# A change to a kernel

A Trainium2 kernel in raw Bass. Each change is traced through the code before it is run; then its result is given, and at the end why.

## The inputs

From the reference program:

~~~python
D_MODEL = 1024
BATCH = 1
SEQ = 512
DEPTH = 2
DEC_BATCH = 1
DEC_SEQ = 2048
PAST_LEN = 128
H_A = 6
HEAD_A = 64
A_W = H_A * HEAD_A
LORA_W = 64
LORA_A = 64
DECAY_SCALE = math.exp(-0.5)
H_B = 6
D_NOPE = 64
D_ROPE = 32
D_QK = D_NOPE + D_ROPE
D_V = 64
B_W = H_B * D_V
Q_RANK = 192
KV_RANK = 128
ROPE_THETA = 10000.0
Q_BLOCK = 128
C_GROUPS = 4
C_W = 256
C_GW = C_W // C_GROUPS
CHUNK = 128
D_MIX = A_W + B_W + C_W
CONV_W = 3
A_CONV_COLS = 3 * A_W + 2 * LORA_W + 2 * LORA_A
IN_COLS = A_CONV_COLS + A_W + Q_RANK + KV_RANK + D_ROPE + B_W + 3 * C_W
NORM_EPS = 1e-6
GN_EPS = 64e-5
kernel_name = "hybrid_rwkv7_mla_gmlp_encoder"
_drawn_inputs = setup_inputs
def setup_inputs(seed: int = 0) -> dict:
    key = jax.random.key(seed)
    ks = jax.random.split(key, 32)
    n = lambda i, shape: jax.random.normal(ks[i], shape, jnp.float32)
    D = D_MODEL
    conv_base = jnp.array([0.25, 1.0, 0.25], jnp.float32)[None, :, None]
    return {
        'x_prompt': n(0, (BATCH, SEQ, D)),
        'x_sample': n(1, (DEC_BATCH, DEC_SEQ, D)),
        'c_prompt': n(2, (BATCH, D)),
        'c_sample': n(3, (DEC_BATCH, D)),
        'norm_w': 1.0 + 0.02 * n(4, (DEPTH, D)),
        'ada_w': n(5, (DEPTH, D, 3 * D)) * (0.5 * D ** -0.5),
        'ada_b': 0.1 * n(6, (DEPTH, 3 * D)),
        'w_in': n(7, (DEPTH, D, IN_COLS)) * D ** -0.5,
        'conv_a': conv_base + 0.1 * n(8, (DEPTH, CONV_W, A_CONV_COLS)),
        'decay_w0': 0.5 * n(9, (DEPTH, 2, A_W)),
        'decay_up': n(10, (DEPTH, 2, LORA_W, A_W)) * (0.5 * LORA_W ** -0.5),
        'iclr_a0': 0.5 * n(11, (DEPTH, 2, A_W)),
        'iclr_up': n(12, (DEPTH, 2, LORA_A, A_W)) * (0.5 * LORA_A ** -0.5),
        'k_k': 0.85 + 0.05 * n(13, (DEPTH, A_W)),
        'k_a': 1.0 + 0.05 * n(14, (DEPTH, A_W)),
        'r_k': 0.1 * n(15, (DEPTH, H_A, HEAD_A)),
        'gn_w': 1.0 + 0.02 * n(16, (DEPTH, A_W)),
        'gn_b': 0.02 * n(17, (DEPTH, A_W)),
        'q_norm_w': 1.0 + 0.02 * n(18, (DEPTH, Q_RANK)),
        'w_uq': n(19, (DEPTH, Q_RANK, H_B * D_QK)) * Q_RANK ** -0.5,
        'kv_norm_w': 1.0 + 0.02 * n(20, (DEPTH, KV_RANK)),
        'w_ukv': n(21, (DEPTH, KV_RANK, H_B * (D_NOPE + D_V))) * KV_RANK ** -0.5,
        'qk_q_norm_w': 1.0 + 0.02 * n(22, (DEPTH, D_QK)),
        'qk_k_norm_w': 1.0 + 0.02 * n(23, (DEPTH, D_QK)),
        'sgu_ln_w': 1.0 + 0.02 * n(24, (DEPTH, C_W)),
        'sgu_ln_b': 0.02 * n(25, (DEPTH, C_W)),
        'w_s': n(26, (DEPTH, C_GROUPS, CHUNK, CHUNK)) * (0.5 * CHUNK ** -0.5),
        'b_s': 1.0 + 0.1 * n(27, (DEPTH, C_GROUPS, CHUNK)),
        'w_out': n(28, (DEPTH, D_MIX, D)) * D_MIX ** -0.5,
    }
def setup_inputs(seed=0):
    import zlib
    import numpy as np
    out = dict(_drawn_inputs(seed))
    spreads = {}
    factors = {'norm_w': 3.784,
     'decay_up': 3.206,
     'k_k': 200.0,
     'k_a': 3.819,
     'gn_w': 187.608,
     'gn_b': 190.743,
     'q_norm_w': 26.461,
     'w_uq': 3.477,
     'kv_norm_w': 29.683,
     'qk_q_norm_w': 29.965,
     'qk_k_norm_w': 27.729,
     'sgu_ln_w': 52.528,
     'sgu_ln_b': 48.112,
     'b_s': 12.842}
    for name, (base, spread) in spreads.items():
        noise = np.random.default_rng([zlib.crc32(name.encode()), seed]).standard_normal(out[name].shape)
        drawn = base * np.exp(spread * noise) if base else spread * noise
        out[name] = __import__('jax').numpy.asarray(drawn.astype(out[name].dtype))
    for name, factor in factors.items():
        out[name] = (out[name] * factor).astype(out[name].dtype)
    return out
~~~

## The kernel

This version passes the check below. Parts that the changes do not touch are left out, as marked.

~~~python
import itertools
import math
from contextlib import ExitStack, contextmanager
import numpy as np
import concourse.bass as bass
from concourse import mybir
F32 = mybir.dt.float32
ALU = mybir.AluOpType
ACT = mybir.ActivationFunctionType
AX = mybir.AxisListType
P = 128
D = 1024
KD = D // P
T0, T1 = 512, 2048
T = T0 + T1
G = 512
NG = T // G
TPG = G // P
# ... lines 19 to 23 left out
NCONV = 11
# ... lines 25 to 36 left out
K_ID, K_BD, K_MA, K_KX, K_LV, K_RST, K_HS, K_HT, K_ALL = np.cumsum(
# ... lines 38 to 40 left out
class Uses:
# ... lines 42 to 47 left out
    def bank(self, label):
        return self.base + self.at[label] % self.banks
# ... lines 50 to 58 left out
def stage(nc, names):
    with ExitStack() as ctx:
        sems = [ctx.enter_context(nc.semaphore(f"{n}_{next(STAGES)}")) for n in names.split()]
        with nc.Block() as block:
            yield (block, *sems)
        for s in sems:
            nc.sync.sem_clear(s)
        nc.all_engine_barrier()
class Chain:
# ... lines 68 to 73 left out
    def wait(self, n=None):
        self.eng.wait_ge(self.sem, self.n if n is None else n)
def build(nc, d):
    ctx = ExitStack()
    with ctx:
        def sb(name, shape, c=ctx):
            return c.enter_context(nc.sbuf_tensor(name, shape, F32))
        ps = ctx.enter_context(nc.psum_tensor("ps", [P, 8, 512], F32))
# ... lines 82 to 86 left out
        ident = kc[:, K_ID:K_ID + P]
        sems = [dict(nc=nc, d=d, ps=ps, kc=kc, col=cols[l], amod=amod, eps=eps, ident=ident) for l in range(LAYERS)]
# ... lines 89 to 115 left out
def modulation_columns(v, ps, col, amod, summed):
# ... lines 117 to 119 left out
    v.tensor_tensor(scale, made[:, 1, :, :, :], column(C_ADAB + KD), ALU.add).then_inc(summed, 1)
    v.wait_ge(summed, 1)
    v.scalar_tensor_tensor(scale, scale, 1.0, column(C_NORM), ALU.add, ALU.mult).then_inc(summed, 1)
    v.tensor_tensor(shift, made[:, 0, :, :, :], column(C_ADAB), ALU.add).then_inc(summed, 1)
def feature_projection(l, wf, wt, wt_in, cols, sg, nc, d, ps, kc, col, amod, eps, ident):
    NS, NO = 4, 4
# ... lines 126 to 146 left out
    with ExitStack() as ctx:
# ... lines 148 to 161 left out
        with stage(nc, "x_in zeroed square_sums roots normed filled act_out dve_out edges centre tapped conv kept0 kept1 o0 o1 o2 o3 g0 g1 first0 first1 first2 first3 "
# ... lines 163 to 223 left out
            def _(p):
                def root(g):
                    p.wait_ge(square_sums, TPG * (g + 1))
                    if g:
                        p.wait_ge(normed, TPG * g)
# ... lines 229 to 231 left out
                def edge(g, m):
                    n = NCONV * g + m
                    emptied(p, ("f", g, m))
                    if n >= NS:
                        p.wait_ge(conv, n - NS + 1)
                    if g == 0 and m == 0:
                        p.wait_ge(zeroed, 1)
# ... lines 239 to 243 left out
                    p.tensor_copy(carry[:, (g + 1) % 2, m, :], z[n % NS][:, G:G + 2]).then_inc(edges, 1)
# ... lines 245 to 253 left out
            def _(a):
# ... lines 255 to 283 left out
                if l == 0:
                    a.wait_ge(made, 1)
                    for b in range(2):
                        a.activation(mrows[64:66, 512 * b:512 * (b + 1)], ps[64:66, BANK_M + b, :], ACT.Copy).then_inc(rows_s, 1)
                for g in range(NG):
                    for m in blocks:
                        a.wait_ge(filled, uses.ready(("f", g, m)))
                        b = ps[:, uses.bank(("f", g, m)), :]
                        if m < NCONV:
                            n = NCONV * g + m
                            if n >= NS:
                                a.wait_ge(conv, n - NS + 1)
                                a.wait_ge(edges, n - NS + 1)
                            a.activation(z[n % NS][:, 2:G + 2], b, ACT.Copy).then_inc(act_out, 1)
                        else:
# ... lines 299 to 301 left out
                            a.activation(go[n % 2][:, :], b, ACT.Copy).then_inc(act_out, 1)
# ... lines 303 to 307 left out
            def _(v):
                def normalise(g):
                    v.wait_ge(roots, 2 * g + 2)
                    for j in range(TPG):
                        v.tensor_scalar(x[:, j, :], x[:, j, :], ss[:, 2, j:j + 1], None, ALU.mult).then_inc(normed, 1)
# ... lines 313 to 320 left out
                def side_taps(g, m):
                    n = NCONV * g + m
                    out, src, w = co[n % NO], z[n % NS], width(g)
                    before, after = (col[:, C_CONV + t * NCONV + m:C_CONV + t * NCONV + m + 1] for t in (0, 2))
                    v.wait_ge(centre, n + 1)
                    if g == T0 // G:
                        v.scalar_tensor_tensor(out[:, 0:1], src[:, 0:1], before, out[:, 0:1], ALU.mult, ALU.add)
                        v.scalar_tensor_tensor(out[:, 2:w], src[:, 2:w], before, out[:, 2:w], ALU.mult, ALU.add).then_inc(tapped, 1)
                        v.wait_ge(tapped, n + 1)
                        v.scalar_tensor_tensor(out[:, 1:w], src[:, 3:w + 2], after, out[:, 1:w], ALU.mult, ALU.add).then_inc(conv, 1)
                    else:
                        v.scalar_tensor_tensor(out[:, 0:w], src[:, 0:w], before, out[:, 0:w], ALU.mult, ALU.add).then_inc(tapped, 1)
                        v.wait_ge(tapped, n + 1)
                        v.scalar_tensor_tensor(out[:, 0:w], src[:, 2:w + 2], after, out[:, 0:w], ALU.mult, ALU.add).then_inc(conv, 1)
                v.memset(carry[:, 0, :, :], 0.0).then_inc(zeroed, 1)
# ... lines 336 to 339 left out
                if l == 0:
# ... lines 341 to 344 left out
                    v.wait_ge(turned, 1)
# ... lines 346 to 349 left out
                for g in range(NG):
# ... lines 351 to 357 left out
                    if g == 0:
# ... lines 359 to 361 left out
                        for c in range(2):
                            rows = slice(64 * c, 64 * c + 2)
                            v.tensor_tensor(gr[rows, :], ps[rows, uses.bank(u), :], gb[rows, :], ALU.add).then_inc(dve_out if c else gate_s, 1)
            @block.tensor
            def _(pe):
                if l == 0:
                    pe.wait_ge(consts_in, 16)
                for u in order:
# ... lines 370 to 373 left out
                    if l == 0 and u == ("h", 0, BANK_M):
# ... lines 375 to 380 left out
                        modulation_turned(pe, ps, mrows, ident).then_inc(turned, 1)
                        pe.wait_ge(amod_s, 3)
                    b = ps[:, uses.bank(u), :]
                    if name == "h":
                        if i == 0:
                            pe.wait_ge(normed, TPG * (g + 1))
# ... lines 387 to 393 left out
                    else:
                        for n, (m0, m1) in enumerate(parts):
# ... lines 396 to 402 left out
def token_projection(l, wt, wt_in, nc, d, ps, kc, col, amod, eps, ident):
# ... lines 404 to 437 left out
    with ExitStack() as ctx:
# ... lines 439 to 462 left out
        with stage(nc, "up h_in0 h_in1 h_in2 rk_in0 rk_in1 val_in low_in ga_in z_filled z_out piece_sent0 piece_sent1 piece_sent2 "
                       "ready keys rk squares lora_in silu filled act_out dve_out norms decayed inverse mixed blended scaled_out bonus_out gated "
                       "g_sent dir_sent0 dir_sent1 l_sent m_in solved turned x_sent xt_sent chain") as (
                block, up, h_in0, h_in1, h_in2, rk_in0, rk_in1, val_in, low_in, ga_in, z_filled, z_out, piece_sent0, piece_sent1, piece_sent2,
                ready, keys, rk, squares, lora_in, silu, filled, act_out, dve_out, norms, decayed, inverse, mixed, blended, scaled_out, bonus_out, gated,
                g_sent, dir_sent0, dir_sent1, l_sent, m_in, solved, turned, x_sent, xt_sent, chain):
# ... lines 469 to 476 left out
            @block.sync
            def _(sp):
# ... lines 479 to 521 left out
                def store_inverse(g):
# ... lines 523 to 525 left out
                    sp.wait_ge(turned, g + 1)
# ... lines 527 to 582 left out
            @block.scalar
            def _(a):
                def empty(n):
# ... lines 586 to 589 left out
                    a.activation(st[:, n % NB, 0:c1 - c0], ps[:, tiles.bank(pieces[n]), 0:c1 - c0], ACT.Copy).then_inc(z_out, 1)
                def sigmoid(kind, g, e, m):
# ... lines 592 to 594 left out
                    a.activation(out[:, m, :], ps[:, uses.bank(u), :], ACT.Sigmoid, bias=col[:, c + e * BA + m:c + e * BA + m + 1]).then_inc(act_out, 1)
# ... lines 596 to 600 left out
                def blocks_out(g, e):
                    if g:
                        a.wait_ge(l_sent, 16 * 2 * TPG * g)
                    for pair in range(2):
                        u = ("L", g, e, pair, 1)
                        a.wait_ge(filled, uses.ready(u))
                        b0 = uses.bank(("L", g, e, pair, 0))
                        for n in range(P // SUB):
                            rows = slice(SUB * n, SUB * (n + 1))
                            source = ps[rows, b0:b0 + 2, 0:2 * BA * CH].rearrange("p o (j m c) -> p o j m c", j=2, c=CH)
                            last = a.activation(lst[e][rows, pair, :, :].rearrange("p j (o m c) -> p o j m c", o=2, c=SUB),
                                                source[:, :, :, :, SUB * (n % 2):SUB * (n % 2) + SUB], ACT.Copy)
                        last.then_inc(act_out, 2)
                def turn(g):
                    a.wait_ge(solved, g + 1)
                    a.activation(M[:, :, :].rearrange("p c (h i) -> p c h i", h=2), Z[:, :, :].rearrange("p i (h c) -> p c h i", h=2), ACT.Copy).then_inc(turned, 1)
# ... lines 617 to 621 left out
                for g in range(NG):
# ... lines 623 to 626 left out
                    for b in range(BA):
                        a.activation(kk[:, b, :], rk_in[g % 2][:, BA + b, :], ACT.Copy, scale=col[:, C_KK + b:C_KK + b + 1]).then_inc(keys, 1)
# ... lines 629 to 636 left out
                    a.activation(norm[:, :], ps[0:NR, uses.bank(("norm", g, 0)), :], ACT.Sqrt).then_inc(act_out, 2)
# ... lines 638 to 650 left out
                    for m in range(BA):
                        last = a.activation(ga[:, m, :], ga[:, m, :], ACT.Copy, scale=col[:, C_GNW + m:C_GNW + m + 1])
# ... lines 653 to 662 left out
                    if g:
                        turn(g - 1)
# ... lines 665 to 670 left out
                for n in range(PER * NG + 1, len(pieces)):
                    if n == len(pieces) - 2:
                        turn(NG - 1)
                    empty(n)
            @block.tensor
            def _(pe):
                def project(n):
# ... lines 678 to 684 left out
                    for k in range(KD):
                        last = pe.matmul(ps[:, tiles.bank(pieces[n]), 0:c1 - c0], hT[j % NH][:, k, :], wt[:, k, c0:c1], start=(k == 0), stop=(k == KD - 1))
                    last.then_inc(z_filled, 1)
                def bank_free(u):
# ... lines 689 to 691 left out
                    return ps[:, uses.bank(u), :]
# ... lines 693 to 696 left out
                def blocks(g, e):
                    pe.wait_ge(scaled_out, 2 * g + e + 1)
                    for pair in range(2):
                        bank_free(("L", g, e, pair, 0))
                        bank_free(("L", g, e, pair, 1))
                        b0 = uses.bank(("L", g, e, pair, 0))
# ... lines 703 to 759 left out
            @block.vector
            def _(v):
                ch = Chain(v, chain)
# ... lines 763 to 781 left out
                def direction(g, e):
                    at, before = (1, 0) if e == 0 else (0, 1)
# ... lines 784 to 788 left out
                    now, prev = pw[:, :, :, at:at + CH], pw[:, :, :, before:before + CH]
# ... lines 790 to 795 left out
                    ch.link(scaled(1, c4(r), now))
# ... lines 797 to 806 left out
                def solve(g):
                    v.wait_ge(m_in, 16 * 2 * (g + 1))
                    if g:
                        v.wait_ge(x_sent, 16 * 2 * g)
                        v.wait_ge(turned, g)
# ... lines 812 to 834 left out
                for g in range(NG):
# ... lines 836 to 844 left out
                    for m in range(BA):
                        u = ("bonus", g, m)
                        v.wait_ge(filled, uses.ready(u))
                        v.tensor_tensor(val[:, m, :], ps[:, uses.bank(u), :], val[:, m, :], ALU.mult).then_inc(dve_out, 1)
                    decay_sums(g, 0)
                    for m in range(BA):
                        u = ("inv", g, m)
                        v.wait_ge(filled, uses.ready(u))
                        v.tensor_tensor(kk[:, m, :], ps[:, uses.bank(u), :], kk[:, m, :], ALU.mult).then_inc(dve_out, 1)
# ... lines 854 to 864 left out
def rwkv_scan(l, nc, d, ps, kc, col, amod, eps, ident):
# ... lines 866 to 872 left out
    def fresh(q, e):
        return q in ((0, T0 // P) if e == 0 else (0, T1 // P))
# ... lines 875 to 878 left out
    def step(q):
        nxt = q + 1
        more = nxt < NT
        T = [[("T", nxt, m)] if more else [] for m in range(BA)]
        A = [[("A", nxt, m)] if more else [] for m in range(BA)]
        ys, xts = solve(nxt) if more else ([], [])
        turn = [[("QK", q - 1, n)] if q else [] for n in range(2)]
        out = [("U", q, 0), ("R", q, 0)] + T[0] + T[1] + [("S", q, 0)] + T[2] + [("U", q, 1)] + A[0] + A[1]
        out += [("R", q, 1)] + turn[0] + ([("S", q, 1)] if more else []) + A[2] + turn[1] + [("O", q)]
# ... lines 888 to 891 left out
    order = [("C", 0)] + [("T", 0, m) for m in range(BA)] + [("A", 0, m) for m in range(BA)] + [("KV", 0)]
# ... lines 893 to 896 left out
    by_act = ("T", "Y", "KV", "U0", "W1", "R", "C", "QKV", "QK")
# ... lines 898 to 900 left out
    for n, u in enumerate(order):
# ... lines 902 to 909 left out
        bank_of[u], bank_before[u] = banks[0], [user[b] for b in banks if user[b] is not None]
        for b in banks:
            user[b], used_at[b] = u, n
    with ExitStack() as ctx:
# ... lines 914 to 949 left out
        with stage(nc, "zeroed loaded rows_in0 rows_in1 rows_in2 blocks_in0 blocks_in1 z_in0 z_in1 filled act_out dve_out spread masked pend_m "
                       "o_sent0 o_sent1 chain va_sent qk_sent c_sums c_roots rope_keys squared tables weighted summed roots rotated") as (
                block, zeroed, loaded, rows_in0, rows_in1, rows_in2, blocks_in0, blocks_in1, z_in0, z_in1, filled, act_out, dve_out, spread, masked, pend_m,
                o_sent0, o_sent1, chain, va_sent, qk_sent, c_sums, c_roots, rope_keys, squared, tables, weighted, summed, roots, rotated):
# ... lines 954 to 962 left out
            @block.sync
            def _(sp):
# ... lines 965 to 994 left out
                def store_out(q):
                    wait_for(sp, "O", q)
                    for s in range(2):
                        for p in range(2):
                            e = p ^ s
                            row = e * T + tile(q, e) * P + CH * p
# ... lines 1001 to 1034 left out
            @block.gpsimd
            def _(p):
# ... lines 1037 to 1074 left out
                def head_roots(q):
                    p.wait_ge(summed, q + 1)
# ... lines 1077 to 1084 left out
                turned = wr[:, 0, :, :].rearrange("p s (x f) -> p s x f", x=2)
                signed = wr[:, 1, :, :].rearrange("p s (x f) -> p s x f", x=2)
                p.tensor_scalar(signed[:, :, 0, :], turned[:, :, 1, :], -1.0, None, ALU.mult).then_inc(weighted, 1)
                p.tensor_copy(signed[:, :, 1, :], turned[:, :, 0, :]).then_inc(weighted, 1)
# ... lines 1089 to 1097 left out
            @block.scalar
            def _(a):
# ... lines 1100 to 1112 left out
                a.wait_ge(zeroed, 3)
                c_squares(0)
                for u in order:
# ... lines 1116 to 1120 left out
                    if name == "T":
# ... lines 1122 to 1124 left out
                        a.activation(tok[q % 2][:, :, m, :, :].rearrange("p e k t -> p e (k t)"), pair(u, 512), ACT.Copy).then_inc(act_out, 1)
                    elif name == "Y":
                        (s,) = rest
                        a.activation(Y[s][:, :, :].rearrange("p h i -> p (h i)"), b1[:, 0:HA * CH], ACT.Copy).then_inc(act_out, 1)
                    elif name == "KV":
                        if q >= 2:
                            wait_pe(a, "U0", q - 2)
                        a.activation(kv[q % 2][:, :, :, :].rearrange("p s h i -> p s (h i)"), pair(u, HA * CH), ACT.Copy).then_inc(act_out, 1)
                    elif name == "U0":
                        if q:
                            wait_for(a, "U", q - 1, 1)
                        a.activation(u0[:, :, :, :].rearrange("p s h i -> p s (h i)"), pair(u, HA * CH), ACT.Copy, scale=-1.0).then_inc(act_out, 1)
                    elif name == "W1":
                        if q:
                            wait_pe(a, "U", q - 1, 1)
                        a.activation(w1[:, :, :, :, :].rearrange("p c e m i -> p c (e m i)"), pair(u, HA * CH), ACT.Copy, scale=-1.0).then_inc(act_out, 1)
                    elif name == "R":
# ... lines 1142 to 1144 left out
                        a.activation(o1[:, s, :, :].rearrange("p (o m) i -> p o (m i)", o=2), pair(u, BA * CH), ACT.Copy).then_inc(act_out, 1)
# ... lines 1146 to 1149 left out
                    elif name == "C":
                        if q:
                            wait_pe(a, "QKV", q - 1, 1)
                        else:
                            a.wait_ge(zeroed, 3)
                        a.activation(cT[:, 0, :], b1[:, 0:P], ACT.Copy, scale=col[:, C_QN:C_QN + 1])
                        a.activation(cT[0:QR - P, 1, :], b1[0:QR - P, P:2 * P], ACT.Copy, scale=col[0:QR - P, C_QN + 1:C_QN + 2])
                        a.activation(cT[:, 2, :], b1[:, 2 * P:3 * P], ACT.Copy, scale=col[:, C_KVN:C_KVN + 1]).then_inc(act_out, 1)
                    elif name == "QKV":
# ... lines 1159 to 1162 left out
                        if n == 0:
                            if q >= 2:
                                wait_pe(a, "QK", q - 2, 1)
                            a.activation(qk[:, 0:HB, :].rearrange("p (n h) f -> p n (h f)", n=2), pair(u, 3 * DQK), ACT.Copy, scale=rq).then_inc(act_out, 1)
                        else:
# ... lines 1168 to 1170 left out
                            a.activation(va[:, :, 0:DV].rearrange("p (n h) f -> p n h f", n=2), b[:, :, :, DN:P], ACT.Copy, scale=rkv)
                            a.activation(qk[:, HB:NH2, 0:DN].rearrange("p (n h) f -> p n h f", n=2), b[:, :, :, 0:DN], ACT.Copy, scale=rkv).then_inc(act_out, 1)
                    elif name == "QK":
# ... lines 1174 to 1176 left out
                        a.activation(qT[:, HB * n:HB * (n + 1), :].rearrange("p (k h) t -> p k (h t)", k=2), pair(u, 3 * P)[0:DQK, :, :], ACT.Copy,
                                     scale=col[0:DQK, C_QKW + n:C_QKW + n + 1]).then_inc(act_out, 1)
            @block.vector
            def _(v):
                ch = Chain(v, chain)
                v.memset(S[0][:, :, :, :], 0.0).then_inc(zeroed, 1)
                v.memset(cT[:, :, :], 0.0).then_inc(zeroed, 1)
                v.memset(va[:, :, :], 1.0).then_inc(zeroed, 1)
# ... lines 1185 to 1189 left out
                def head_sums(q):
                    v.wait_ge(squared, q + 1)
                    v.tensor_reduce(sn[:, 0, :], sq, AX.X, ALU.add).then_inc(summed, 1)
# ... lines 1193 to 1196 left out
                def rotate(q):
                    part = qks[q % 2][:, :, DN:DQK]
                    turned = part.rearrange("p h (x f) -> p h x f", x=2)[:, :, ::-1, :]
# ... lines 1200 to 1203 left out
                    ch.link(v.tensor_tensor(rt[:, 1, :, :].rearrange("p h (x f) -> p h x f", x=2), turned,
# ... lines 1205 to 1207 left out
                for u in order:
# ... lines 1209 to 1232 left out
                    elif name == "S":
# ... lines 1234 to 1238 left out
                        else:
                            v.wait_ge(zeroed, 3)
# ... lines 1241 to 1275 left out
            @block.tensor
            def _(pe):
                pe.wait_ge(zeroed, 3)
                for u in order:
# ... lines 1280 to 1285 left out
                    if name == "T":
# ... lines 1287 to 1289 left out
                        for e in range(2):
                            for n, at_ in enumerate((3, 5, 1, 7)):
                                last = pe.transpose(ps[:, b0 + e, n * P:(n + 1) * P], x[:, e, m, at_:at_ + 2, :].rearrange("p k t -> p (k t)"), ident)
# ... lines 1293 to 1315 left out
                    elif name == "KV":
                        wait_for(pe, "A", q, BA - 1)
                        wait_for(pe, "T", q, BA - 1)
                        for s in range(2):
                            for h, (o, m) in enumerate(heads):
# ... lines 1321 to 1358 left out
                    elif name == "O":
                        wait_for(pe, "U", q, 1)
                        for s in range(2):
                            for h, (o, m) in enumerate(heads):
                                for p in range(2):
                                    last = pe.matmul(ps[HALF[p], b0 + s, h * CH:(h + 1) * CH], mt[:, h, s, B_OUT[p], :], t[:, p ^ s, m, p, HALF[o]], start=True, stop=True)
                    elif name == "C":
                        pe.wait_ge(z_in[q % 2], 32 * (q // 2 + 1))
                        pe.transpose(b[:, 0:P], zb[:, q % 2, 0:P], ident)
                        pe.transpose(b[0:QR - P, P:2 * P], zb[:, q % 2, P:QR], ident)
                        last = pe.transpose(b[:, 2 * P:3 * P], zb[:, q % 2, QR:QR + KVR], ident)
# ... lines 1370 to 1381 left out
                    elif name == "QK":
                        (n,) = rest
                        pe.wait_ge(rotated, q + 1)
                        for h in range(HB):
                            last = pe.transpose(ps[0:DQK, b0 + h // 3, (h % 3) * P:(h % 3 + 1) * P], qks[q % 2][:, HB * n + h, :], ident)
                    last.then_inc(filled, 1)
def mla_attention(l, late, late_in, nc, d, ps, kc, col, amod, eps, ident):
    SCALE = DQK ** -0.5
    NSLOT = 1 + T1 // P
    GROUPS = 1 + T1 // G
# ... lines 1392 to 1398 stand in the diff
    LAST_IN_WO = HB - 2 + HB % 2
    def group_of(n):
        h, s = slots[n]
        return GROUPS * h + (1 + (s - 1) // TPG if s else 0)
    last_slot = {group_of(n): n for n in range(NS)}
    exp_count = []
    for h, s in slots:
# ... lines 1406 to 1408 left out
    due, at = [], 0
    while at < len(pairs):
        n, now = len(due), []
        while at < len(pairs) and len(now) < 2 and last_slot[pairs[at][0]] <= n - 2:
            now.append(pairs[at])
            at += 1
        due.append(now)
    def final_pair(u):
        g, i = u
# ... lines 1418 to 1423 stand in the diff
            return g - GROUPS if h else None
        n = (GROUPS - 1) * h + k - 1 - 2
        return None if n < 0 else GROUPS * (n // (GROUPS - 1)) + n % (GROUPS - 1) + 1
    with ExitStack() as ctx:
        def sb(name, shape):
            return ctx.enter_context(nc.sbuf_tensor(f"att{l}_" + name, shape, F32))
        heads_in = (late[0][:, :, :].rearrange("p k n -> p (k n)"), sb("qk", [P, 2 * T + 2 * T0 + 3 * G])[:, :])
        first = sb("first", [DQK, 2, T0])
        Q_N, Q_R, K_N, K_R = 0, T, 2 * T, 2 * T + T0 + 2 * G
# ... lines 1433 to 1437 left out
        oT = sb("oT", [P, 2, G])
# ... lines 1439 to 1444 left out
            h, k = divmod(g, GROUPS)
            return PTs[((GROUPS - 1) * h + k - 1) % 2] if k else PTp
        def evict_target(n, x):
            h, s = slots[n]
            if s == 0:
                return PTp[:, 0:TPG, x * P:(x + 1) * P]
            j = (s - 1) % TPG
            return turned_to(group_of(n))[:, TPG * x:TPG * (x + 1), j * P:(j + 1) * P]
        bank = lambda b: ps[:, b, :].rearrange("p (j c) -> p j c", c=P)
        with stage(nc, "in0 in1 first_in v_in0 v_in1 scored maxed exps turned act_t dve_t summed o_out o_turned normed sent0 sent1 zeroed chain") as (
                block, in0, in1, first_in, v_in0, v_in1, scored, maxed, exps, turned, act_t, dve_t, summed, o_out, o_turned, normed, sent0, sent1, zeroed, chain):
            arrived, v_in, sent = (in0, in1), (v_in0, v_in1), (sent0, sent1)
            @block.sync
            def _(sp):
                def load_queries(h, c0, c1, sem):
                    w, rows = heads_in[h % 2], d["qkt"][h * DQK:(h + 1) * DQK, c0:c1]
                    for r in HALF:
                        sp.dma_start(w[r, Q_N + c0:Q_N + c1], rows[0:DN, :]).then_inc(sem, 16)
                    for r in STRIP:
                        sp.dma_start(w[r, Q_R + c0:Q_R + c1], rows[DN:DQK, :]).then_inc(sem, 16)
                def load_first_keys(h, sem):
                    w, rows = heads_in[h % 2], d["qkt"][(HB + h) * DQK:(HB + h + 1) * DQK, 0:T0]
                    for r in HALF:
                        sp.dma_start(w[r, K_N:K_N + T0], rows[0:DN, :]).then_inc(sem, 16)
                    for r in STRIP:
                        sp.dma_start(w[r, K_R:K_R + T0], rows[DN:DQK, :]).then_inc(sem, 16)
                def load_keys(h, sem):
                    w, rows = heads_in[h % 2], d["qkt"][(HB + h) * DQK:(HB + h + 1) * DQK, T0:T]
                    for n, r in enumerate(HALF):
                        sp.dma_start(w[r, K_N + T0:K_R], rows[0:DN, 2 * G * n:2 * G * (n + 1)]).then_inc(sem, 16)
                    for n, r in enumerate(STRIP):
                        sp.dma_start(w[r, K_R + T0:K_R + T0 + G], rows[DN:DQK, G * n:G * (n + 1)]).then_inc(sem, 16)
                def load_head(h, sem):
                    load_queries(h, 0, T, sem)
                    load_first_keys(h, sem)
                    load_keys(h, sem)
                def load_v(h):
# ... lines 1482 to 1489 stand in the diff
                wo, ws, ln = late
                sp.dma_start(ws[:, :, :], d["w_s"][l * P:(l + 1) * P, :].rearrange("p (g n) -> p g n", g=CG)).then_inc(late_in, 16)
                sp.dma_start(ln[:, :, :].rearrange("p a n -> p (a n)"), d["rows"][l:l + 1, R_LNW:R_LNW + 2 * CW].to_broadcast([P, 2 * CW])).then_inc(late_in, 16)
                for h in range(HB):
                    if h + 2 < HB:
                        sp.wait_ge(scored, 4 * NSLOT * (h + 1))
                        sp.wait_ge(summed, GROUPS * (h + 1))
                        load_head(h + 2, arrived[h % 2])
                        load_v(h + 2)
                    if h == LAST_IN_WO:
                        sp.wait_ge(scored, 4 * NSLOT * (h + 1))
                        sp.dma_start(wo[:, :, :], d["w_out"][:, l * KD:(l + 1) * KD, :]).then_inc(late_in, 16)
                    sp.wait_ge(normed, GROUPS * (h + 1))
                    sp.dma_start(d["ob"].rearrange("(n p) c -> p n c", p=P)[:, :, h * DV:(h + 1) * DV], outs[h % 2][:, :, :]).then_inc(sent[h % 2], 16)
                sp.wait_ge(late_in, 48 * (l + 1))
                sp.wait_ge(sent0, 16 * ((HB + 1) // 2))
                sp.wait_ge(sent1, 16 * (HB // 2))
            @block.tensor
            def _(pe):
                def scores(n):
                    h, s = slots[n]
                    w = heads_in[h % 2]
                    if h == 0 and s == 0:
                        pe.wait_ge(first_in, 32)
# ... lines 1514 to 1521 stand in the diff
                    def rows64(c):
                        t, k0 = (c, 0) if s == 0 else (TPG - 1 + s, T0 + G * (KEYS[c] % 2))
                        q, k = w[HALF[c % 2], Q_N + t * P:Q_N + (t + 1) * P], w[HALF[c % 2], K_N + k0:K_N + k0 + G]
                        return pe.matmul(ps[:, c, :], q, k, start=(c < 2), stop=(c >= 2))
                    def rows32(c):
                        t, k0 = (c, 0) if s == 0 else (TPG - 1 + s, T0)
# ... lines 1528 to 1530 left out
                        freed(c)
                        rows64(c)
                    for c in range(4):
                        if c >= 2:
                            freed(c)
                        last = rows32(c)
                        if c < 2:
# ... lines 1538 to 1549 stand in the diff
                    h, k = divmod(g, GROUPS)
                    if i == 0:
                        if k == 0:
                            pe.wait_ge(v_in[h % 2], 16 * (h // 2 + 1))
                        pe.wait_ge(act_t, 2 * (last_slot[g] + 1))
                        pe.wait_ge(dve_t, 2 * (last_slot[g] + 1))
                        if g:
                            pe.wait_ge(o_out, g)
                    V, PT = Vs[h % 2], turned_to(g)
                    for half in range(2):
                        kb = 2 * i + half
                        last = pe.matmul(ps[DV * half:DV * half + DV, BANK_O, :], V[:, TPG + TPG * KEYS[kb // TPG] + kb % TPG if k else kb, 0:DV], PT[:, kb, :],
                                         start=(i == 0), stop=final_pair((g, i)))
                    if final_pair((g, i)):
# ... lines 1564 to 1590 stand in the diff
                    h, s = slots[n]
                    g = group_of(n) % GROUPS
                    if half == 0:
                        a.wait_ge(maxed, n + 1)
                        if n >= 2:
                            a.wait_ge(turned, 4 * (n - 1))
                    if s == 0:
                        for j in range(2 * half, 2 * half + 2):
                            a.activation(pr[:, n % 2, j * G:(j + 1) * G], ps[:, j, :], ACT.Exp, bias=nb[:, n % 2, j:j + 1], scale=SCALE,
                                         accum_out=sums[:, h % 2, 0, j, 0:1]).then_inc(exps, 1)
                    else:
                        a.activation(pr[:, n % 2, 2 * half * G:2 * (half + 1) * G], ps[:, 2 * half:2 * half + 2, :].rearrange("p b n -> p (b n)"),
                                     ACT.Exp, bias=nb[:, n % 2, 0:1], scale=SCALE,
                                     accum_out=sums[:, h % 2, g, (s - 1) % TPG, half:half + 1]).then_inc(exps, 1)
                def turned_out(n, x):
                    before = buffer_user_before(group_of(n))
# ... lines 1607 to 1625 stand in the diff
                            a.wait_ge(o_turned, g - 1)
                        a.activation(oT[:, g % 2, :], ps[:, BANK_O, :], ACT.Copy).then_inc(o_out, 1)
            @block.vector
            def _(v):
                ch = Chain(v, chain)
                for b in range(2):
                    v.memset(sums[:, b, :, :, :], 0.0).then_inc(zeroed, 1)
                def maxima(n):
                    h, s = slots[n]
                    if s == 0:
                        v.wait_ge(scored, 4 * n + 4)
                        ch.link(v.tensor_reduce(mx[:, n % 2, :], ps[:, 0:4, :], AX.X, ALU.max))
                        ch.wait()
                        v.tensor_scalar(nb[:, n % 2, :], mx[:, n % 2, :], -SCALE, None, ALU.mult).then_inc(maxed, 1)
                    else:
                        for half in range(2):
                            v.wait_ge(scored, 4 * n + 2 * half + 2)
                            ch.link(v.tensor_reduce(mx[:, n % 2, half:half + 1], ps[:, 2 * half:2 * half + 2, :].rearrange("p b n -> p (b n)"), AX.X, ALU.max))
                        ch.wait()
                        v.tensor_scalar(nb[:, n % 2, 0:1], mx[:, n % 2, 0:1], mx[:, n % 2, 1:2], -SCALE, ALU.max, ALU.mult).then_inc(maxed, 1)
                def turned_out(n, x):
                    before = buffer_user_before(group_of(n))
# ... lines 1648 to 1654 stand in the diff
                    ch.link(v.tensor_tensor(rec[:, 0, :], sums[:, h % 2, k, :, 0], sums[:, h % 2, k, :, 1], ALU.add))
# ... lines 1656 to 1662 stand in the diff
                    ch.wait()
                    if h >= 2 and k == 0:
                        v.wait_ge(sent[h % 2], 16 * (h // 2))
# ... lines 1666 to 1680 stand in the diff
    BW = HB * DV
    wo, ws, ln = late
    residual_of, result_to = d["x"] if l == 0 else d["xs"], d["out"] if l == LAYERS - 1 else d["xs"]
    order = []
    for n in range(NT):
        if n == 0:
# ... lines 1687 to 1694 left out
    with ExitStack() as ctx:
# ... lines 1696 to 1714 left out
        with stage(nc, "in0 in1 in2 in3 rest0 rest1 rest2 rest3 gate_in gates silu yb_s filled act_out dve_out stats rsv lnd yc_s cent squared vars rsn ya_s added chain sent0 sent1 sent2 sent3 "
                       "a0 a1 a2 a3 a4 a5 a6 a7 made rows_s turned amod_s") as (
                block, in0, in1, in2, in3, rest0, rest1, rest2, rest3, gate_in, gates, silu, yb_s, filled, act_out, dve_out, stats, rsv, lnd, yc_s, cent,
                squared, vars_, rsn, ya_s, added, chain, sent0, sent1, sent2, sent3,
                a0, a1, a2, a3, a4, a5, a6, a7, made, rows_s, turned, amod_s):
            arrived, rest, sent = (in0, in1, in2, in3), (rest0, rest1, rest2, rest3), (sent0, sent1, sent2, sent3)
# ... lines 1721 to 1727 left out
            @block.sync
            def _(sp):
                def load(n):
                    b = n % TPG
                    rows = slice(n * P, (n + 1) * P)
                    sp.dma_start(oa[b][:, 0, :], d["oa"][rows, :]).then_inc(arrived[b], 16)
                    sp.dma_start(oa[b][:, 1, :], d["oa"][T + n * P:T + (n + 1) * P, :]).then_inc(arrived[b], 16)
                    sp.dma_start(z[b][:, :], d["zt"][rows, Z_GB:WT]).then_inc(arrived[b], 16)
# ... lines 1736 to 1760 left out
            @block.scalar
            def _(a):
                def turned_out(u):
                    name, n = u
                    b0, nb = (3, 3) if name == "yb" else (6, 2)
                    a.wait_ge(filled, uses.ready(u))
                    a.activation(yT[n % TPG][:, b0:b0 + nb, :].rearrange("p b t -> p (b t)"), ps[:, uses.bank(u), 0:nb * P], ACT.Copy).then_inc(act_out, 1)
                for n in range(NT):
                    b, k = here(n)
                    a.wait_ge(arrived[b], 48 * k)
# ... lines 1771 to 1774 left out
                    turned_out(("yb", n))
                    turned_out(("yc", n))
            @block.gpsimd
# ... lines 1778 to 1788 left out
            @block.vector
            def _(v):
                ch = Chain(v, chain)
                heads = lambda t: t.rearrange("p (h f) -> p h f", f=DH)
                def statistics(n):
                    b, k = here(n)
                    v.wait_ge(arrived[b], 48 * k)
# ... lines 1796 to 1822 left out
                def gate_c(n):
# ... lines 1824 to 1828 left out
                    ch.link(v.tensor_tensor(t.rearrange("p (g c) -> p g c", c=CGW), ps[:, uses.bank(u), 0:CW].rearrange("p (g c) -> p g c", c=CGW),
# ... lines 1830 to 1838 left out
                def turn_a(n):
# ... lines 1840 to 1842 left out
                    ch.link(v.tensor_tensor(yT[j][:, 0:BA, :], ps[:, uses.bank(u), 0:BA * P].rearrange("p (m t) -> p m t", t=P), gn[:, :, j * P:(j + 1) * P], ALU.mult))
                    ch.wait()
                    v.tensor_tensor(yT[j][:, 0:BA, :], yT[j][:, 0:BA, :], bn[:, :, j * P:(j + 1) * P], ALU.add).then_inc(dve_out, 1)
                def residual(n, c):
# ... lines 1847 to 1849 left out
                    v.tensor_tensor(tmp[:, c, :], ps[:, uses.bank(u), :], gate[:, min(n // TPG, 1), w], ALU.mult).then_inc(dve_out, 1)
# ... lines 1851 to 1859 left out
                for n in range(NT):
# ... lines 1861 to 1878 left out
                    if more and n == FIRST + KD:
                        v.wait_ge(turned, 1)
                        modulation_columns(v, ps, cols[l + 1], amod, amod_s)
            @block.tensor
            def _(pe):
                def bank_free(u):
# ... lines 1885 to 1887 left out
                    return ps[:, uses.bank(u), :]
# ... lines 1889 to 1893 left out
                for u in order:
# ... lines 1895 to 1903 left out
                    elif name == "p":
# ... lines 1905 to 1915 left out
                        if more and c[0] == 0 and n == FIRST + KD:
                            last.then_inc(filled, 1)
                            pe.wait_ge(rows_s, 4)
                            modulation_turned(pe, ps, mrows, ident).then_inc(turned, 1)
                            continue
                    else:
                        turn, first, nb, ready = {"yb": (ob[j], 0, 3, yb_s), "ya": (oa[j][:, 0, :], 0, 3, ya_s), "yc": (z[j], V_, 2, yc_s)}[name]
                        pe.wait_ge(ready, n + 1)
                        for m in range(nb):
                            last = pe.transpose(b[:, m * P:(m + 1) * P], turn[:, first + m * P:first + (m + 1) * P], ident)
                    last.then_inc(filled, 1)
def shape_constants():
# ... lines 1928 to 1934 left out
    for s in range(2):
# ... lines 1936 to 1938 left out
        for q, m in enumerate((np.where(half == 0, incl, incl_v), strict, strict_v, np.where(half == 0, incl_v, incl))):
# ... lines 1940 to 1950 left out
    pos = np.concatenate([np.arange(T0), np.arange(T1)]).astype(np.float32)
# ... lines 1952 to 1954 left out
def kernel(**i):
# ... lines 1956 to 1988 left out
    scratch = {"xs": (T, D), "gate": (2, D), "zf": (NFB * P, T + 4), "zt": (T, WT), "ht": (D, T), "sc": (2 * P, T // CH * SCW),
               "pe": (2 * BA * P, T // CH), "lb": (2 * NG * BA * (G // SUB), 2 * SUB * SUB), "xi": (4 * NG * BA * (G // SUB), 2 * SUB * SUB), "gn": (BA * P, T), "bn": (BA * P, T), "oa": (2 * T, HA * DH), "ob": (T, HB * DV),
               "qkt": (2 * HB * DQK, T), "va": (T, HB * (DV + 1))}
    for n, shape in scratch.items():
        d[n] = nc.dram_tensor("s_" + n, shape, F32, kind="Internal").ap()
    d["out"] = nc.dram_tensor("out", (T, D), F32, kind="ExternalOutput").ap()
# ... lines 1995 to 1997 left out
    return y[None, 0:T0], y[None, T0:]
~~~

## The check

Each version is built for the chip and then run in the instruction-level simulator with its race detector on. The run must end, and the outputs must be finite and agree with the reference within bounds. A version can fail by a data race, a semaphore race, a deadlock, NaN or inf, wrong values, a read of memory that it has not written, or a refusal by the build. The simulator fills memory that was never written with NaN and refuses most reads of bytes that still belong to an earlier tile.

## Change 1, to the kernel above

~~~diff
--- before.py
+++ after.py
@@ -1392,7 +1392,7 @@
     KB1 = T1 // P
     slots = [(h, s) for h in range(HB) for s in range(NSLOT)]
     NS = len(slots)
-    BANK_T, BANK_O, BANK_F = 4, 6, 7
+    BANK_O, RING = 6, (4, 5, 7)
     HALF = (slice(0, DN), slice(DN, P))
     STRIP = [slice(DR * n, DR * (n + 1)) for n in range(4)]
     KEYS = (0, 2, 1, 3)
@@ -1418,6 +1418,17 @@
         return i == (1 if g % GROUPS == 0 else KB1 // 2 - 1)
     def summed_in(n):
         return [g for g, i in due[n] if final_pair((g, i))] if 0 <= n < len(due) else []
+    turns = []
+    for n in range(1, len(due) + 1):
+        if n <= NS:
+            turns += [("x", n - 1, x) for x in range(4)]
+        turns += [("out", g) for g in summed_in(n - 1)]
+    place = {u: i for i, u in enumerate(turns)}
+    def ring(*u):
+        return RING[place[u] % len(RING)]
+    def ring_before(*u):
+        i = place[u] - len(RING)
+        return turns[i] if i >= 0 else None
     def buffer_user_before(g):
         h, k = divmod(g, GROUPS)
         if k == 0:
@@ -1482,8 +1493,9 @@
                     sp.dma_start(Vs[h % 2][:, :, :], d["va"].rearrange("(n p) c -> p n c", p=P)[:, :, h * (DV + 1):(h + 1) * (DV + 1)]).then_inc(v_in[h % 2], 16)
                 for n in range(2):
                     sp.dma_start(first[:, n, :], d["qkt"][HB * DQK * n:HB * DQK * n + DQK, 0:T0]).then_inc(first_in, 16)
-                load_queries(0, T0, T, arrived[0])
-                load_keys(0, arrived[0])
+                load_queries(0, T0, T0 + G, first_in)
+                load_keys(0, first_in)
+                load_queries(0, T0 + G, T, arrived[0])
                 load_v(0)
                 load_head(1, arrived[1])
                 load_v(1)
@@ -1514,8 +1526,10 @@
                         for c in range(4):
                             pe.matmul(ps[:, c, :], first[:, 0, c * P:(c + 1) * P], first[:, 1, :], start=True, stop=True).then_inc(scored, 1)
                         return
-                    if s == (1 if h == 0 else 0):
-                        pe.wait_ge(arrived[h % 2], 16 * 18 * (h // 2 + 1) - (16 * 6 if h % 2 == 0 else 0))
+                    if h == 0 and s == 1:
+                        pe.wait_ge(first_in, 32 + 16 * 12)
+                    if s == (1 + TPG if h == 0 else 0):
+                        pe.wait_ge(arrived[h % 2], 16 * 18 * (h // 2 + 1) - (16 * 12 if h % 2 == 0 else 0))
                     def freed(c):
                         if n:
                             pe.wait_ge(exps, exp_count[n - 1][c])
@@ -1538,12 +1552,20 @@
                             last.then_inc(scored, 1)
                     for c in range(2, 4):
                         rows64(c).then_inc(scored, 1)
+                def ring_free(*u):
+                    before = ring_before(*u)
+                    if before is None:
+                        return
+                    if before[0] == "out":
+                        pe.wait_ge(normed, before[1] + 1)
+                    else:
+                        n, x = before[1:]
+                        pe.wait_ge(act_t if x % 2 else dve_t, 2 * n + x // 2 + 1)
                 def turn(n, x):
                     pe.wait_ge(exps, exp_count[n][x])
-                    if 2 * n + x // 2:
-                        pe.wait_ge(dve_t if x % 2 else act_t, 2 * n + x // 2)
+                    ring_free("x", n, x)
                     for k in range(TPG):
-                        last = pe.transpose(ps[:, BANK_T + x % 2, k * P:(k + 1) * P],
+                        last = pe.transpose(ps[:, ring("x", n, x), k * P:(k + 1) * P],
                                             pr[:, n % 2, (TPG * x + k) * P:(TPG * x + k + 1) * P], ident)
                     last.then_inc(turned, 1)
                 def weigh(g, i):
@@ -1564,27 +1586,21 @@
                         last.then_inc(summed, 1)
                 def turn_out(g):
                     pe.wait_ge(o_out, g + 1)
-                    if g:
-                        pe.wait_ge(normed, g)
+                    ring_free("out", g)
                     for j in range(TPG):
-                        last = pe.transpose(ps[:, BANK_F, j * P:(j + 1) * P], oT[:, g % 2, j * P:(j + 1) * P], ident)
+                        last = pe.transpose(ps[:, ring("out", g), j * P:(j + 1) * P], oT[:, g % 2, j * P:(j + 1) * P], ident)
                     last.then_inc(o_turned, 1)
                 for n in range(len(due) + 1):
                     now = due[n] if n < len(due) else []
                     if n < NS:
                         scores(n)
-                    turns = 1 <= n <= NS
-                    if turns:
-                        turn(n - 1, 0)
+                    for u in now:
+                        weigh(*u)
+                    if 1 <= n <= NS:
+                        for x in range(4):
+                            turn(n - 1, x)
                     for g in summed_in(n - 1):
                         turn_out(g)
-                    if turns:
-                        turn(n - 1, 1)
-                    for u in now:
-                        weigh(*u)
-                    if turns:
-                        turn(n - 1, 2)
-                        turn(n - 1, 3)
             @block.scalar
             def _(a):
                 def exponentials(n, half):
@@ -1607,19 +1623,19 @@
                     if before is not None:
                         a.wait_ge(summed, before + 1)
                     a.wait_ge(turned, 4 * n + x + 1)
-                    a.activation(evict_target(n, x), bank(BANK_T), ACT.Copy).then_inc(act_t, 1)
+                    a.activation(evict_target(n, x), bank(ring("x", n, x)), ACT.Copy).then_inc(act_t, 1)
                 for n in range(len(due)):
-                    turns = 1 <= n <= NS
+                    turning = 1 <= n <= NS
                     if n == 0:
                         a.wait_ge(zeroed, 2)
-                    if turns:
-                        turned_out(n - 1, 0)
                     if n < NS:
                         exponentials(n, 0)
+                    if turning:
+                        turned_out(n - 1, 1)
                     if n < NS:
                         exponentials(n, 1)
-                    if turns:
-                        turned_out(n - 1, 2)
+                    if turning:
+                        turned_out(n - 1, 3)
                     for g in summed_in(n):
                         a.wait_ge(summed, g + 1)
                         if g >= 2:
@@ -1648,7 +1664,7 @@
                     if before is not None:
                         v.wait_ge(summed, before + 1)
                     v.wait_ge(turned, 4 * n + x + 1)
-                    v.tensor_copy(evict_target(n, x), bank(BANK_T + 1)).then_inc(dve_t, 1)
+                    v.tensor_copy(evict_target(n, x), bank(ring("x", n, x))).then_inc(dve_t, 1)
                 def normalise(g):
                     h, k = divmod(g, GROUPS)
                     v.wait_ge(exps, exp_count[last_slot[g]][3])
@@ -1656,7 +1672,7 @@
                     ch.wait()
                     ch.link(v.reciprocal(rec[:, 1, :], rec[:, 0, :]))
                     v.wait_ge(o_turned, g + 1)
-                    b = ps[:, BANK_F, :].rearrange("p (j c) -> p j c", c=P)
+                    b = bank(ring("out", g))
                     ch.link(v.tensor_copy(halves[:, :, :], b[:, :, 0:DV]))
                     ch.wait()
                     ch.link(v.tensor_tensor(halves[:, :, :], b[:, :, DV:P], halves[:, :, :], ALU.add))
@@ -1666,15 +1682,14 @@
                     v.tensor_tensor(outs[h % 2][:, TPG * k:TPG * (k + 1), :], halves[:, :, :],
                                     rec[:, 1, :].unsqueeze(2).to_broadcast([P, TPG, DV]), ALU.mult).then_inc(normed, 1)
                 for n in range(len(due) + 1):
-                    turns = 1 <= n <= NS
+                    turning = 1 <= n <= NS
                     if n < NS:
                         maxima(n)
-                    if turns:
-                        turned_out(n - 1, 1)
+                    if turning:
+                        turned_out(n - 1, 0)
+                        turned_out(n - 1, 2)
                     for g in summed_in(n - 1):
                         normalise(g)
-                    if turns:
-                        turned_out(n - 1, 3)
 def out_projection(l, late, late_in, cols, sg, nc, d, ps, kc, col, amod, eps, ident):
     ZW = WT - Z_GB
     U_, V_, GC_ = Z_U - Z_GB, Z_V - Z_GB, Z_GC - Z_GB
~~~

### Trace

1. The hunks, in order.
- Constants: `BANK_T, BANK_F` go; `RING = (4, 5, 7)` and `BANK_O = 6` stand.
- Tables: `turns`, `place`, `ring`, `ring_before` are added, indexing transposes of slots and of outputs.
- Sync: queries for columns T0..T0+G and the sample keys of head 0 now increment `first_in`; queries T0+G..T increment `arrived[0]`.
- PE `scores`: a new wait on `first_in` at h 0, s 1; the `arrived` wait moves to s 5 with offset 16*12.
- PE `turn`, `turn_out`: waits come from `ring_free`; banks come from `ring`.
- PE loop: `weigh` comes first, then four turns, then `turn_out`.
- ACT: evicts x 1 and 3, after exponentials 0 and 1.
- DVE: evicts x 0 and 2, then normalises from `ring("out", g)`.

2. Bank table against PE issue order. `turns` lists, for n from 1 to len(due), x 0..3 of slot n-1 and then outs of `summed_in(n - 1)`. The PE loop issues the same sequence, since `summed_in(-1)` is empty at n=0. First trips: (0,0) bank 4, (0,1) bank 5, (0,2) bank 7, (0,3) bank 4, (1,0) bank 5. Bank 6 is never in the ring, and scores keep banks 0..3. The names agree.

3. Are the ring waits the right counts? For ("x", n, x) the wait is `2 * n + x // 2 + 1` on `act_t` if x is odd, else on `dve_t`. DVE does x 0 then 2, giving counts 2n+1 and 2n+2. ACT does x 1 then 3, giving 2n+1 and 2n+2. (0,3) in bank 4 waits `dve_t` 1, the eviction of (0,0). (1,0) in bank 5 waits `act_t` 1, the eviction of (0,1). For an out, `normed` reaches g+1 on the last DVE operation of `normalise(g)`. Each new PE write therefore follows its bank's last reader, and the PSUM bank-collision rule holds between these accesses.

4. Can the new loop order deadlock? Middle trip n: `scores(n)` needs `exps` of slot n-1, given by ACT trip n-1. `weigh` of due[n] has `last_slot <= n - 2`, so it needs at most 2(n-1) on `act_t` and `dve_t`, both reached in trip n-1. `turn(n-1, 3)` needs the DVE eviction of (n-1, 0), which comes after `maxima(n)`, whose scores PE has already issued. ACT's `turned_out(n - 1, 1)` sits before `exponentials(n, 1)`; PE's turn (n-1, 1) needs `exps` of n-1 only. With an out between, x sequence 0,1,2,3,out,0',1',2' makes 2' wait on `normed` of that out; DVE normalises at the end of trip n-1 once `o_turned` came, which PE issued in its trip n-1. No cycle appears.

5. The output path. At a group's final pair PE increments `summed` in trip n. ACT copies `oT` at the end of its trip n, after evictions that need PE's trip n turns. PE's `turn_out` comes in trip n+1 after `o_out`. In the last trip, n = len(due), PE turns out and DVE normalises; ACT's range(len(due)) covers `summed_in(n)` for the last pair. `oT[:, g % 2, :]` is guarded by `o_turned >= g-1`. Closed.

6. PT reuse. A turned-out copy waits `summed` of `before + 1`. Previously evictions x 0 and 1 in trip n could be needed before `weigh` of due[n]; now `weigh` comes earlier on PE, so the wait can only be met sooner. `pr[:, n % 2]` is still guarded by `turned >= 4 * (n - 1)`.

7. Which columns do slots s 1..4 of head 0 read? `t = TPG - 1 + s` gives 4..7, columns 512..1023, exactly T0..T0+G. s 5 gives t 8, column 1024 = T0+G, hence the moved wait at `1 + TPG` is placed right. Keys for the sample come under `load_keys(0, first_in)`.

8. DMA totals. `load_queries` issues 2 + 4 = 6 DMAs and `load_keys` 2 + 4 = 6. On `first_in`: 2 + 6 + 6 = 14 DMAs, final value 224, and the s 1 wait is 32 + 192 = 224. On `arrived[0]`: 6 DMAs, 96; the wait at s 5 is 288 - 192 = 96. Head 2 adds 18 DMAs after `scored` for all of head 0, reaching 384 = 576 - 192. Those totals agree.

9. Does the older wait still mean what it did? PE at n=0 runs `pe.wait_ge(first_in, 32)`, then reads `first[:, 0, ...]` and `first[:, 1, :]`. Sync issues:
`sp.dma_start(first[:, n, :], ...).then_inc(first_in, 16)` twice, then at once `load_queries(0, T0, T0 + G, first_in)` and `load_keys(0, first_in)`. Nothing waits between them, so up to 14 DMAs are in flight on one semaphore. Before the change only the two `first` loads incremented it, and 32 was its total, reachable only with both complete.

10. Could the 32 come from others? Each DMA's 16 is a sum of increments by separate engines, and the DMA page of the Trainium skill says completion is not FIFO per issuing engine. With HWDGE the issuing sequencer also writes 16 - k at once. `first[:, n, :]` has DQK = 96 partitions, k = 16; each increment waits on its own engine. The 32- or 64-row loads that follow can finish on some engines while another engine still holds a share of the `first` rows. For example, 31 increments from the `first` loads plus one from a `w[r, Q_N + ...]` load give 32 with one engine's `first` data missing. The same page warns of two in-flight DMAs sharing one semaphore in this way. PE then multiplies bytes that may not have landed.

11. Is there another edge that orders them? The first PE work in this stage is this matmul on `first`; the `in0` and `v_in` waits come later. Sync's first wait, after the late loads, is on `scored` and does not hold back the extra `first_in` loads. No edge closes it. The 224 wait is itself sound because it is the full total.

12. Forecast. The ring, the order and the counts hold. The fault is the partial wait on `first_in` at 32, which increments of twelve unordered later DMAs can meet; this is present in the program on every schedule, while the stale read of `first` needs particular timing. The semaphore race is therefore expected to be reported first, with the data race on `first` as its consequence. The remaining doubt is whether the simulator treats one queue's completions as ordered.

Verdict before the run: it fails with a semaphore race (chance of passing: 9 in 100).

### Result

The version failed with a semaphore race.

~~~text
SemaphoreRace: PE (I-16889) waits for semaphore $221 first_in_119 >= 32, which can be met by SP (I-16743) (incremented it to 16), SP (I-16744) (incremented it to 32) and also by SP (I-16749) (incremented it to 112), SP (I-16750) (incremented it to 128): on hardware the wait may pass after either.
~~~

## Trying a fix

Steps 9 and 10 found this: the wait `first_in >= 32` can be met by I-16743 and I-16744, the two `first` loads, or with help from I-16749 and I-16750, later loads on `first_in`. The twelve later loads need their own semaphore, with 192 as its full total.

~~~diff
--- before.py
+++ after.py
@@ -1463,6 +1463,6 @@
             return turned_to(group_of(n))[:, TPG * x:TPG * (x + 1), j * P:(j + 1) * P]
         bank = lambda b: ps[:, b, :].rearrange("p (j c) -> p j c", c=P)
-        with stage(nc, "in0 in1 first_in v_in0 v_in1 scored maxed exps turned act_t dve_t summed o_out o_turned normed sent0 sent1 zeroed chain") as (
-                block, in0, in1, first_in, v_in0, v_in1, scored, maxed, exps, turned, act_t, dve_t, summed, o_out, o_turned, normed, sent0, sent1, zeroed, chain):
+        with stage(nc, "in0 in1 first_in sample_in v_in0 v_in1 scored maxed exps turned act_t dve_t summed o_out o_turned normed sent0 sent1 zeroed chain") as (
+                block, in0, in1, first_in, sample_in, v_in0, v_in1, scored, maxed, exps, turned, act_t, dve_t, summed, o_out, o_turned, normed, sent0, sent1, zeroed, chain):
             arrived, v_in, sent = (in0, in1), (v_in0, v_in1), (sent0, sent1)
             @block.sync
@@ -1494,6 +1494,6 @@
                 for n in range(2):
                     sp.dma_start(first[:, n, :], d["qkt"][HB * DQK * n:HB * DQK * n + DQK, 0:T0]).then_inc(first_in, 16)
-                load_queries(0, T0, T0 + G, first_in)
-                load_keys(0, first_in)
+                load_queries(0, T0, T0 + G, sample_in)
+                load_keys(0, sample_in)
                 load_queries(0, T0 + G, T, arrived[0])
                 load_v(0)
@@ -1528,5 +1528,5 @@
                         return
                     if h == 0 and s == 1:
-                        pe.wait_ge(first_in, 32 + 16 * 12)
+                        pe.wait_ge(sample_in, 16 * 12)
                     if s == (1 + TPG if h == 0 else 0):
                         pe.wait_ge(arrived[h % 2], 16 * 18 * (h // 2 + 1) - (16 * 12 if h % 2 == 0 else 0))
~~~

`first_in` again gets only its two loads, so 32 is its total. `sample_in` gets six query and six key loads, 192, before slot 1 reads them; `arrived[0]` keeps 96 for slot 5. The risk is one more semaphore, but the stage then has 20 against more in other stages. A fault in the ring that the first report hid remains possible, though its counts and order retrace cleanly. Chance of passing: 90 in 100.

The patched version passed the check.

The run confirms that separate totals satisfy the race checks: 32 on `first_in` and 192 on `sample_in`. It names no fault in the ring or the reordered loops, though neither was run alone and the patched version was not run on a chip. The patch cures the fault and adds no wait: the early sample loads, the later queries on `arrived[0]` and slot 0's early start all stay. No other printed place needs the same mend.

## Why change 1 failed

The deciding rule is the check's: an increment that a wait for at least a count did not count races when it is ordered neither after the wait nor after the increments that the wait counted, and the wait can also be met with it in place of one of those. The Trainium skill's DMA page gives the reason: each transfer's 16 counts engines that finish separately, and completion is not FIFO per issuing engine.

Before the change only the two `first` loads incremented `first_in`, so 32 meant that both had landed. A chip could be harmed: the page reports stale data from two in-flight DMAs that share a semaphore. A stale `first` was not observed in a run.

The trace in hindsight. Steps 9 and 10 decided it. Recounted, the totals 224, 96 and 384 in step 8 hold.

Step 1 says of the PE loop that "`weigh` comes first", but `scores(n)` still comes before it.

Step 4 is false in "PE's turn (n-1, 1) needs `exps` of n-1 only": `turn` also calls `ring_free`. For ("x", 1, 1), place 5, it waits for `dve_t` 2, the eviction of (0, 2). That count comes from DVE's previous trip, so no cycle follows. The `exp_count` thresholds and the order of `pairs` rest on left-out lines.

Step 12's doubt is settled for the two later loads that the message names: the simulator does not treat their completions as ordered after those of the `first` loads. The message does not name the other ten. The data race that it expected as a consequence is not named in the message. The patched version keeps the ring and the reordered loops and passes, which supports the conclusions of steps 2 to 6 for the simulator only.

To carry over. When a change adds DMAs to a semaphore that already has a waiter, recheck every older wait on it: a threshold that was the full total becomes a partial count that later unordered DMAs can meet.
